# A change to a kernel

A Trainium2 kernel in raw Bass. Each change is traced through the code before it is run; then its result is given, and at the end why.

## The inputs

From the reference program:

~~~python
D_MODEL = 1024
BATCH = 1
SEQ = 256
DEPTH = 2
N_MIXERS = 2
HEAD_DIM = 64
MEM_LEN = 256
MEM_HEADS = 4
MEM_WIDTH = MEM_HEADS * HEAD_DIM
MIX_WIDTH = D_MODEL - MEM_WIDTH
CONV_WIDTH = 31
MOBA_HEADS = MIX_WIDTH // HEAD_DIM
MOBA_BLOCK = 256
MOBA_TOPK = 3
Q_CHUNK = 64
N_GROUPS = 4
EXPERTS_PER_GROUP = 8
EXPERT_TOPK = 2
D_EXPERT = 512
LN_EPS = 1e-5
DEEPNORM_ALPHA = (2 * DEPTH) ** 0.25
DEEPNORM_BETA = (8 * DEPTH) ** -0.25
N_CONV_LAYERS = (DEPTH + 1) // 2
N_MOBA_LAYERS = DEPTH // 2
ROPE_THETA = 10000.0
NORM_EPS = 1e-6
Q_BLOCK = 128
BIG = 1e9
NSA_HEADS = 8
NSA_KV_GROUPS = 2
NSA_HEADS_PER_GROUP = NSA_HEADS // NSA_KV_GROUPS
CMP_BLOCK = 32
CMP_STRIDE = 16
CMP_HIDDEN = 256
SLC_BLOCK = 64
SLC_TOPK = 16
WINDOW = 512
NSA_WIDTH = NSA_HEADS * HEAD_DIM
NSA_KV_WIDTH = NSA_KV_GROUPS * HEAD_DIM
DIFF_HEADS = 4
DIFF_QK_WIDTH = DIFF_HEADS * 2 * HEAD_DIM
DIFF_V_DIM = 2 * HEAD_DIM
DIFF_WIDTH = DIFF_HEADS * DIFF_V_DIM
SGU_CHUNK = 128
SGU_GROUPS = 4
SGU_WIDTH = 512
def setup_inputs(seed=0):
    out = dict(first_inputs(seed))
    for name, value in second_inputs(seed + 1).items():
        if name != "x":
            out[name + "_2"] = value
    return out
def setup_inputs(seed=0):
    import zlib
    import numpy as np
    out = dict(_drawn_inputs(seed))
    spreads = {}
    factors = {'conv_ln_g': 5.135,
     'conv_ln_b': 3.993,
     'b_rg': 7.473,
     'b_re': 5.455,
     'cmp_pos_k_2': 34.195,
     'cmp_pos_v_2': 3.013,
     'diff_lk1_2': 5.392,
     'diff_lk2_2': 22.432,
     'sgu_norm_2': 7.36,
     'b_merge_2': 8.0,
     'diff_subln_2': 2.715}
    for name, (base, spread) in spreads.items():
        noise = np.random.default_rng([zlib.crc32(name.encode()), seed]).standard_normal(out[name].shape)
        drawn = base * np.exp(spread * noise) if base else spread * noise
        out[name] = __import__('jax').numpy.asarray(drawn.astype(out[name].dtype))
    for name, factor in factors.items():
        out[name] = (out[name] * factor).astype(out[name].dtype)
    return out
~~~

## The kernel

This version passes the check below. Parts that the changes do not touch are left out, as marked.

~~~python
import math
import numpy as np
import concourse.bass as bass
from concourse import mybir
from collections import namedtuple
from contextlib import ExitStack
F = mybir.dt.float32
FR = mybir.dt.float32r
I32 = mybir.dt.int32
ACT = mybir.ActivationFunctionType
ALU = mybir.AluOpType
AX = mybir.AxisListType
# ... lines 13 to 15 left out
UNIT = 4096
# ... lines 17 to 46 left out
    at, cols = {}, []
    k = 0
    for name, a in c.items():
        at[name] = (k, a.shape[1])
# ... lines 51 to 53 left out
class Paper:
    def then_inc(self, sem, by=1):
        return self
# ... lines 57 to 61 left out
class Seq:
# ... lines 63 to 71 left out
    def at(self, *key):
        return 0 if self.known is None else self.known[key]
    def has(self, *key):
        return self.known is not None and key in self.known
    def wait_ge(self, sem, value):
        if value > self.seen.get(id(sem), 0):
            self.e.wait_ge(sem, value)
            self.seen[id(sem)] = value
    def own(self, but=0):
        self.wait_ge(self.done, self.n - but)
class Unit:
    def __init__(self, src, a, n, slot, halves=1):
        self.src, self.halves, self.slot = src, halves, slot
        self.before, slot.unit, self.freed, self.after = slot.unit, self, None, None
# ... lines 86 to 88 left out
        for h in range(halves):
            slot.loads[h] += 1
            self.nth.append(slot.loads[h])
class Slot:
    def __init__(self, ap, *landed):
        self.ap, self.landed, self.loads, self.unit = ap, landed, [0, 0], None
class Piece:
    def __init__(self, k, unit, ap, hi, lo, before):
        self.k, self.unit, self.ap, self.before = k, unit, ap, before
        a, n = ap.shape[1], ap.shape[2]
        self.a = a
        self.hi, self.lo = (t[:, 0:a * n].rearrange("p (a n) -> p a n", a=a) for t in (hi, lo))
class Job:
    def __init__(self, tag, q, k, causal, buf, gate=None, lam=None, heads=2):
        self.tag, self.q, self.k, self.causal, self.heads = tag, q, k, causal, heads
        self.gate, self.lam = gate, lam
        self.before, self.value, self.need, self.need_a, self.banks, self.turns = None, None, None, None, None, None
        self.P, self.PT, self.sm, self.nm, self.r4 = buf
    def keys(self, t):
        return 128 * (t + 1) if self.causal else 256
def bc_mid(a, k):
    return a.unsqueeze(1).broadcast_to([a.shape[0], k, a.shape[1]])
def bc_end(a, k):
    return a.unsqueeze(len(a.shape)).broadcast_to([*a.shape, k])
def major(w, n0, n1):
    return w.rearrange("(p c) n -> p c n", p=128)[:, :, n0:n1]
def rows(w, n0, n1):
    return w.rearrange("(c p) n -> p c n", p=128)[:, :, n0:n1]
def two(a):
    return a.rearrange("p (t d) -> p t d", t=2)
def eights(a):
    return a[:, 0:2048].rearrange("p (c t) -> p c t", c=8)
def program(nc, I, out):
    const_at, const_np = constants()
    with ExitStack() as ctx:
        def sem(name):
            return ctx.enter_context(nc.semaphore(name))
        def sb(name, n, dt=F, of=ctx):
            return of.enter_context(nc.sbuf_tensor(name, [128, n], dt))
        def scope(*spec):
# ... lines 129 to 135 stand in the diff
        OVER = ("hot", "hotw", "rows", "rowsin", "g0in", "g0", "g1in", "g1", "u0in", "u0", "u1in", "u1", "silu", "gated",
                "turn", "turned", "d0in", "d0", "d1in", "d1", "y", "back", "added", "rolled", "next")
# ... lines 138 to 147 stand in the diff
        RB = sb("RB", 144)[:, :].rearrange("p (l k n) -> p l k n", l=2, k=2)
        GF = sb("GF", 32)[:, :].rearrange("p (l k c) -> p l k c", l=2, k=2)
        GN = sb("GN", 32)[:, :].rearrange("p (l k c) -> p l k c", l=2, k=2)
        W2 = sb("W2", 512)
        CS = sb("CS", 512)
        FLAG = sb("FLAG", 2, I32)
        NLAM = sb("NLAM", 2)[:, :]
        COS, SIN = CS[:, 0:256], CS[:, 256:512]
        ps = ctx.enter_context(nc.psum_tensor("ps", [128, 8, 512], F))
        banks = [ps[:, i, :] for i in range(8)]
        def C(name):
            k, n = const_at[name]
            return CST[:, k:k + n]
        places = {}
# ... lines 162 to 168 stand in the diff
            return SM[:, k:k + n]
        loads, pieces, feeds = [], [], {}
        turn = [0]
        into = dict(ring=ring)
        def begin(name, pool):
            feeds[name] = [len(pieces), 0]
            into.update(name=name, pool=pool)
        def unit(src, a, n, halves=1):
            u = Unit(src, a, n, into["ring"][turn[0] % len(into["ring"])], halves)
            turn[0] += 1
            loads.extend((u, h) for h in range(u.halves))
            return u
        def cut(u, ap):
            pool = into["pool"]
            hi, lo, before = pool.pop(0)
            pieces.append(Piece(len(pieces), u, ap, hi, lo, before))
            pool.append((hi, lo, pieces[-1]))
            feeds[into["name"]][1] += 1
            u.freed = [(1, ("lo", pieces[-1].k))]
        def dense(src, a, n, by="n"):
            u = unit(src, a, n)
            if a * n <= 2048:
                parts = [u.ap]
            elif by == "a":
                k = (a + 1) // 2
                parts = [u.ap[:, 0:k], u.ap[:, k:a]]
            else:
                parts = [u.ap[:, :, 0:256], u.ap[:, :, 256:n]]
            for ap in parts:
                cut(u, ap)
        def wide(w, lo, hi, by="n"):
            for n in range(lo, hi, 512):
                dense(major(w, n, min(n + 512, hi)), 8, min(512, hi - n), by)
        with ExitStack() as b1:
            GB, MK, MV = (sb(x, n, F, b1) for x, n in (("GB", 2048), ("MK", 1024), ("MV", 512)))
# ... lines 204 to 206 left out
            MIX, MOE = [], []
            for l in range(2):
                AR, XH, XL, YH, YL, *W = scope((f"ARm{l}", 11144, F), *[(f"{x}m{l}", 2048, FR) for x in ("XH", "XL", "YH", "YL")],
                                               *[(f"W{x}m{l}{i}", 2048, FR) for x in "HL" for i in range(2)])
                MIX.append((W, (eights(XH), eights(XL)), (YH, YL), AR))
                begin(f"mix{l}", [(W[i], W[2 + i], None) for i in range(2)])
                if l == 0:
                    kv = unit(major(I["w_mem_kv"], 0, 512), 8, 512, 2)
                    for n in (0, 256):
                        cut(kv, kv.ap[:, :, n:n + 256])
                    w = I["conv_w_in"][0]
                    wide(w, 1536, 1792)
                    both = [unit(major(w, n, n + 512), 8, 512) for n in (0, 768)]
                    for n in (0, 256):
                        for u in both:
                            cut(u, u.ap[:, :, n:n + 256])
                    wide(w, 512, 768)
                    wide(w, 1280, 1536)
                else:
                    w = I["moba_w_in"][0]
                    for n in (2304, 512, 1280, 2048):
                        wide(w, n, n + 256)
                    qkv = [unit(major(w, n, n + 512), 8, 512) for n in (0, 768, 1536)]
                    for n in (0, 256):
                        for u in qkv:
                            cut(u, u.ap[:, :, n:n + 256])
                if l == 0:
                    for n in range(0, 1024, 512):
                        dense(rows(I["w_o"][l], n, n + 512), 8, 512)
                else:
                    both = [unit(rows(I["w_o"][l], n, n + 512), 8, 512) for n in (0, 512)]
# ... lines 238 to 250 stand in the diff
                for n, (pair, q) in enumerate(order):
                    us = []
                    for x in range(2):
                        e = (l, (2 * pair + x) // 8, (2 * pair + x) % 8)
                        if q < 2:
                            src = major(I[("w_gate", "w_up")[q]][e], 0, 512), 8, 512
                        else:
                            src = I["w_down"][e].rearrange("(p c) n -> p c n", p=128), 4, 1024
                        u = Unit(*src, slots[0], 2 if n == 4 or n > 45 else 1)
                        if slots[0] in extra:
                            u.after = (l, extra.index(slots[0]))
                        slots.append(slots.pop(0))
                        u.freed = [(0, ("moe", l, pair, q, h)) for h in range(2)]
                        us.append(u)
                    loads.extend((u, h) for h in range(us[0].halves) for u in us)
                    MU[pair][q] = us
                _, XP = scope((f"over{l}", 5632, F), (f"XP{l}", 2048, F))
                MOE.append((t, MU, two(XP[:, :])))
        CV = [sb(f"C{x}{i}", 2048, FR) for x in "HL" for i in range(2)]
        CV = [(CV[i], CV[2 + i], None) for i in range(2)]
        XTHL = sb("XTHL", 4096, FR)[:, :].rearrange("p (c t) -> p c t", c=8)
        XT = XTHL[:, :, 0:256], XTHL[:, :, 256:512]
        NG1 = sb("NG1", 1024)[:, :]
        DR = sb("DR", 256)[:, :].rearrange("p (t m) -> p t m", t=2)
        B2, RAWS = [], []
        k = turn[0] % 4
        into["ring"], WORK = (ring[k:] + ring[:k])[0:3], (ring[k:] + ring[:k])[3].ap
        turn[0] = 0
        for l in range(2):
            with ExitStack() as m:
                O2 = [sb(f"{x}{l}", 3072, FR, m) for x in ("OH", "OL")]
# ... lines 282 to 286 left out
            w = I["w_in_2"][l]
# ... lines 288 to 290 left out
            for k, n in enumerate(("cmp_k_w1_2", "cmp_v_w1_2")):
                u = unit(I[n][l].rearrange("(j p) n -> p j n", p=128), 16, 256)
# ... lines 293 to 300 left out
            for br in range(3):
                for h in range(2):
                    k = 1024 * br + 512 * h
                    wide(I["w_merge_2"][l], k, k + 512)
                    dense(rows(I["w_branch_%s_2" % "abc"[br]][l], 512 * h, 512 * h + 512), 4, 512)
            for n in range(0, 1024, 512):
                dense(rows(I["w_out_2"][l], n, n + 512), 8, 512, "a")
            begin(f"ffn{l}", CV)
            for n in range(0, D_FF, 512):
                for w in ("w_ffn1_2", "w_ffn3_2"):
                    wide(I[w][l], n, min(n + 512, D_FF))
            w2 = rows(I["w_ffn2_2"][l], 0, 1024)
# ... lines 313 to 319 left out
        def take(key, i=None):
            if i is None:
# ... lines 322 to 324 left out
            if last is not None:
                assert a.known is None or a.has(*last) or v.has(*last), last
# ... lines 327 to 514 left out
        def v_normed(j):
# ... lines 516 to 519 left out
            if j.gate is not None:
                v.own()
                v.e.tensor_tensor(rt, rt, j.gate, ALU.mult).then_inc(dve_done, v.put())
            if j.lam is not None:
                v.own()
                v.e.tensor_scalar(rt[:, :, 1], rt[:, :, 1], j.lam, None, ALU.mult).then_inc(dve_done, v.put())
            v.own()
            for t in range(2):
                ks = j.keys(t)
                if j.lam is not None:
# ... lines 530 to 538 left out
            if j.lam is not None:
# ... lines 540 to 610 left out
                if i:
                    fill(i)
                if i + 2 < n:
                    v_max(jobs[i + 2], range(k - 2, 2))
                if i:
                    out(jobs[i - 1])
        def a_attend(jobs, out=nothing, fill=nothing, begun=False):
            n = len(jobs)
            if not begun:
                a_exp(jobs[0])
            fill(0)
            for i in range(n + 1):
                if i:
                    a_turned(jobs[i - 1])
                if i + 1 < n:
                    a_exp(jobs[i + 1])
                if i:
                    fill(i)
                    out(jobs[i - 1])
        def chain(jobs, value, n=3):
            for i, j in enumerate(jobs):
                j.before, j.value = jobs[i - 2] if i > 1 else None, value[i]
                j.banks, j.turns = (2 * i % n, (2 * i + 1) % n), n
            return jobs
        def buffers(P, PT):
            return [(P[i], PT[i], small(f"sum{i}", 4), small(f"max{i}", 4), small(f"inv{i}", 4)) for i in range(2)]
        def mix_area(l, k, n):
            return MIX[l][3][:, k:k + n]
        MEM = two(mix_area(0, 0, 2048))
        DW = mix_area(0, 9396, 186)
        VR, PR, DWR = mix_area(0, 2048, 128), mix_area(0, 2176, 128), mix_area(0, 2304, 768)
# ... lines 642 to 683 stand in the diff
            def mem_ready(t):
                p.wait_ge(cst_in, 16)
                p.wait_ge(mem_in[t], 16)
            def x_ready(t):
                p.wait_ge(x_in, 16)
            p_transposed("mem", MEM, mem_ready)
            pc = p_piece("mix0", 0)
            p.wait_ge(dve_done, v.at("mem", 1, 4))
            for j in range(2):
                p_feat(("mk", j), pc, j * 128, ms)
            p_transposed("x0", X, x_ready)
            pc = p_piece("mix0", 1)
            for t in range(2):
                p_toks(("mv", t), pc, t, ms)
            b = take(("vec", 0))
            p.wait_ge(vec_in, VEC_IN)
            p.e.transpose(b[:, 0:68], VR[0:68, :], C("ident")[0:68, 0:68])
            p.e.transpose(b[:, 68:132], PR[0:64, :], C("ident")[0:64, 0:64]).then_inc(pe_done, p.put("vec", 0))
            b = take(("vec", 1))
            for j in range(6):
                m = p.e.transpose(b[:, j * 31:j * 31 + 31], DWR[0:31, j * 128:j * 128 + 128], C("ident")[0:31, 0:31])
            m.then_inc(pe_done, p.put("vec", 1))
        def act_memory():
            a.wait_ge(cst_in, 16)
            a.e.activation(EYE, C("ident"), ACT.Copy).then_inc(act_done, a.put())
            a.e.activation(UNSEEN, C("madd"), ACT.Copy).then_inc(act_done, a.put())
# ... lines 710 to 715 stand in the diff
                a.wait_ge(pe_done, p.at("mv", t))
                a.e.activation(MV[:, t, :], tile("mv", t)[:, 0:256], ACT.Copy).then_inc(act_done, a.put("mv", t))
        def dve_memory():
            v_transposed("mem", ms)
            v_next("mix0", 0)
            for j in range(2):
                b = tile("mk", j)
                v.wait_ge(pe_done, p.at("mk", j))
                v.wait_ge(pool_done, g.at("zero mk"))
                v.e.tensor_copy(MK[0:64, j, 0, :], b[0:64, 0:256])
                v.e.tensor_copy(MK[64:128, j, 1, :], b[64:128, 0:256]).then_inc(dve_done, v.put("mk", j))
            v_transposed("x0", MIX[0][1])
            v_next("mix0", 1)
            v.wait_ge(pe_done, p.at("vec", 0))
            v.e.tensor_copy(VT[:, 0:132], tile("vec", 0)[:, 0:132]).then_inc(dve_done, v.put("vec", 0))
            v.wait_ge(pe_done, p.at("vec", 1))
            v.e.tensor_copy(DW, tile("vec", 1)[:, 0:186]).then_inc(dve_done, v.put("vec", 1))
        def dve_router():
            b = mix_area(0, 6836, 288).rearrange("p (c n) -> p c n", c=8)
            v.wait_ge(route_in, ROUTE_IN)
            for l in range(2):
                w = WR[:, 288 * l:288 * l + 288].rearrange("p (c n) -> p c n", c=8)
                v.own()
                v.e.tensor_tensor(b, w, bc_end(GF[:, l, 1, :], 36), ALU.mult).then_inc(dve_done, v.put())
                v.own()
                v.e.tensor_tensor(w, w, bc_end(GF[:, l, 0, :], 36), ALU.mult).then_inc(dve_done, v.put("router", l))
                v.e.reduce_sum(RB[:, l, 1, :], b.rearrange("p c n -> p n c"), AX.X).then_inc(dve_done, v.put())
                v.own()
                v.e.reduce_sum(RB[:, l, 0, :], w.rearrange("p c n -> p n c"),
                               AX.X).then_inc(dve_done, v.put("router parts"))
        def dve_router_sums():
# ... lines 747 to 749 left out
            v.e.tensor_tensor(RB[:, :, 1, :], rb[:, :, 1, :], BR[:, :].rearrange("p (l n) -> p l n", l=2),
# ... lines 751 to 807 left out
        def pe_conv():
            p.wait_ge(dve_done, v.at("x0", 1, 4))
            for s, n in enumerate(U_ORDER):
# ... lines 811 to 815 left out
            for n, (k, j) in enumerate(pe_taps):
# ... lines 817 to 837 left out
            for n, j in enumerate(SUMS):
# ... lines 839 to 844 left out
        def act_conv():
            def diag(n):
# ... lines 847 to 849 left out
                a.wait_ge(dve_done, v.at("vec", 1))
                a.e.activation(DG[:, n % 8, :], C("ident"), ACT.Identity,
                               scale=DWJ[:, j, k:k + 1]).then_inc(act_done, a.put("tap", n))
            for s, n in enumerate(U_ORDER):
# ... lines 854 to 873 left out
            load_gb(I["ln1_g"][0], I["ln1_b"][0])
# ... lines 875 to 880 left out
            for n, j in enumerate(SUMS):
# ... lines 882 to 898 left out
        def dve_conv():
# ... lines 900 to 921 left out
            for s, n in enumerate(U_ORDER):
# ... lines 923 to 944 left out
            for n, (k, j) in enumerate(taps_c):
# ... lines 946 to 1000 left out
        for i, part in enumerate((6, 7, 4, 5, 0, 1, 2, 3)):
            moba_jobs[i].part = part
            moba_jobs[i].need, moba_jobs[i].need_a = (("k", i - 2), ("q", i - 2)) if i > 1 else (None, ("qm", i))
        def pe_moba():
# ... lines 1005 to 1020 left out
            for i in range(8):
                if i < 6:
                    for n, q in enumerate("qk"):
# ... lines 1024 to 1042 left out
        def act_moba():
# ... lines 1044 to 1049 left out
            load_gb(I["ln1_g"][1], I["ln1_b"][1])
# ... lines 1051 to 1126 left out
        def pe_conv_out():
            ys = tuple(eights(t) for t in MIX[0][2])
            for i, (n, t) in enumerate(WO_BEGUN):
# ... lines 1130 to 1149 left out
        def pe_logits(l, t):
            m = moes[l]
            b = take(("logits", l, t))
            for c in range(8):
                if c % 4 == 0:
                    p.wait_ge(act_done, a.at(f"xt{l}", t, c))
                i = p.e.matmul(b[0:36, 0:128], m.wr[:, c, :], m.XT[:, c, t * 128:t * 128 + 128], start=c == 0, stop=c == 7)
# ... lines 1157 to 1236 left out
        for l in range(2):
            m = Moe()
            t, m.units, XP = MOE[l]
# ... lines 1240 to 1255 left out
            m.wr = WR[:, 288 * l:288 * l + 288].rearrange("p (c n) -> p c n", c=8)
# ... lines 1257 to 1272 left out
            assert k + 256 <= 3072
# ... lines 1274 to 1422 left out
        def dve_gather(l, q):
            m = moes[l]
            for c in (0, 4):
                b = tile("xg", l, q, c).rearrange("p (k s) -> p k s", k=2)
                v.wait_ge(pe_done, p.at("xg", l, q, c))
                for k in range(2):
                    v.e.tensor_scalar(m.XG[:, c + k, :], b[:, k, :], GF[:, l, 0, c + k:c + k + 1],
                                      GF[:, l, 1, c + k:c + k + 1], ALU.mult, ALU.add).then_inc(dve_done, v.put("xg", l, q, c))
# ... lines 1431 to 1438 left out
        def act_gather(l, q):
            m = moes[l]
            for c in (2, 6):
                b = tile("xg", l, q, c).rearrange("p (k s) -> p k s", k=2)
                a.wait_ge(pe_done, p.at("xg", l, q, c))
                for k in range(2):
                    a.e.activation(m.XG[:, c + k, :], b[:, k, :], ACT.Identity, bias=GF[:, l, 1, c + k:c + k + 1],
                                   scale=GF[:, l, 0, c + k:c + k + 1]).then_inc(act_done, a.put("xg", l, q, c))
# ... lines 1447 to 1469 left out
            a.e.activation(m.H, tile("up", l, pair, 0), ACT.Silu).then_inc(act_done, a.put("up", l, pair, 0))
# ... lines 1471 to 1474 left out
            v.e.tensor_tensor(m.H, m.H, tile("up", l, pair, 1), ALU.mult).then_inc(dve_done, v.put("up", l, pair, 1))
# ... lines 1476 to 1500 left out
        def pe_last_down(l):
            m = moes[l]
            bs = [[take(("down", l, pair, n), i) for n, i in enumerate(ii)] for pair, ii in ((14, (B_Y0, B_Y1)), (15, (B_G, B_U)))]
# ... lines 1504 to 1600 left out
        def dve_moe(l):
# ... lines 1602 to 1625 left out
                    dve_hot_weights(l, pair // 2 + 1)
                dve_up(l, pair)
                if 0 < pair < 15:
                    dve_back(l, pair - 1, 0)
                if more:
                    dve_gather(l, pair // 2 + 1)
                dve_turn(l, pair)
                if 0 < pair < 15:
                    dve_back(l, pair - 1, 1)
                if more:
                    dve_places(l, pair // 2 + 1)
                if pair < 14:
                    dve_down(l, pair)
                if l == 0 and pair == 3:
                    dve_angles()
            some = over_flag(v, l)
            dve_down(l, 14)
            dve_back(l, 14, 0)
            dve_back(l, 14, 1)
            dve_down(l, 15, (0,))
            dve_down(l, 15, (1,))
            dve_back(l, 15, 0)
            dve_back_stats(0, 0)
            dve_back_stats(1, 0)
            dve_back(l, 15, 1)
            for t in range(2):
                dve_back_stats(t, 1)
            v.own()
            v.name("moe sum", l)
            dve_over(l, some)
            for t in range(2):
# ... lines 1657 to 1679 stand in the diff
            v.own()
            for l in range(2):
                v.e.tensor_scalar(NLAM[:, l:l + 1], NLAM[:, l:l + 1], -(0.8 - 0.6 * math.exp(-0.3 * l)), None,
                                  ALU.add).then_inc(dve_done, v.put())
            ang, kk = SIN, COS
            v.own()
            v.e.tensor_copy(ang, COS.bitcast(I32)).then_inc(dve_done, v.put())
            v.own()
            v.e.tensor_scalar(ang, ang, C("freq"), None, ALU.mult).then_inc(dve_done, v.put())
            v.own()
            v.e.tensor_scalar(kk, ang, 1.0 / (2 * math.pi), 12582912.0, ALU.mult, ALU.add).then_inc(dve_done, v.put())
            v.own()
            v.e.tensor_scalar(kk, kk, -12582912.0, None, ALU.add).then_inc(dve_done, v.put())
            c1 = 6.28125
            c2 = float(np.float32(np.round((2 * math.pi - c1) * 2 ** 20) / 2 ** 20))
            c3 = float(np.float32(2 * math.pi - c1 - c2))
            for c in (c1, c2, c3):
                v.own()
                v.e.scalar_tensor_tensor(ang, kk, -c, ang, ALU.mult, ALU.add).then_inc(dve_done, v.put())
            pi = float(np.nextafter(np.float32(math.pi), np.float32(0)))
            v.own()
            v.e.tensor_scalar(ang, ang, pi, -pi, ALU.min, ALU.max).then_inc(dve_done, v.put())
            v.own()
            v.e.tensor_scalar(kk, ang, math.pi / 2, -2 * math.pi, ALU.is_gt, ALU.mult).then_inc(dve_done, v.put())
            v.own()
            v.e.scalar_tensor_tensor(kk, ang, math.pi / 2, kk, ALU.add, ALU.add).then_inc(dve_done, v.put())
            v.own()
            v.e.tensor_scalar(kk, kk, pi, -pi, ALU.min, ALU.max).then_inc(dve_done, v.put("angles"))
        def act_angles():
            a.wait_ge(dve_done, v.at("lam", 1))
            a.e.activation(small("lam e", 4), small("lam", 4), ACT.Exp).then_inc(act_done, a.put("lam"))
            a.wait_ge(dve_done, v.at("angles"))
            a.e.activation(COS, COS, ACT.Sin).then_inc(act_done, a.put())
            a.e.activation(SIN, SIN, ACT.Sin).then_inc(act_done, a.put("angles"))
# ... lines 1714 to 1719 left out
        for l in range(2):
# ... lines 1721 to 1728 left out
            o.gate, o.up, o.down = (I[w][l].rearrange("g e (p c) n -> (g e) p c n", p=128)
                                    for w in ("w_gate", "w_up", "w_down"))
            overs.append(o)
        def over_flag(s, l):
            s.wait_ge(dve_done, v.at("flag", l))
            return None if s.known is None else s.e.value_load(FLAG[0:1, l:l + 1], min_val=0, max_val=1)
# ... lines 1735 to 1738 left out
        def pe_over(l, some):
            o, m = overs[l], moes[l]
            if p.known is None:
# ... lines 1742 to 1784 left out
        def act_over(l, some):
# ... lines 1786 to 1788 left out
            if a.known is None:
# ... lines 1790 to 1817 left out
        def dve_over(l, some):
            o, m = overs[l], moes[l]
            if v.known is None:
# ... lines 1821 to 1826 left out
            with e.If(some > 0):
                over_ready(e, l)
                for r in range(2):
# ... lines 1830 to 1834 left out
                    with e.Fori(0, 32) as i:
# ... lines 1836 to 1843 left out
                        for c in range(8):
                            e.tensor_scalar(o.XF[:, c, :], banks[c // 4][:, (c % 4) * 128:(c % 4) * 128 + 128],
                                            GF[:, l, 0, c:c + 1], GF[:, l, 1, c:c + 1], ALU.mult, ALU.add)
# ... lines 1847 to 1877 left out
            v.own()
            v.e.scalar_tensor_tensor(s, mv[:, 0:1], mv[:, 0:1], mv[:, 1:2], ALU.mult, ALU.add).then_inc(dve_done, v.put())
            v.own()
            v.e.tensor_scalar(r, s, 1.0, 1e-6, ALU.mult, ALU.add).then_inc(dve_done, v.put("var", tag, t))
        def v_scale(tag, t):
            r = small(f"sd{t}", 1)
            v.wait_ge(act_done, a.at("sd", tag, t))
            v.e.reciprocal(r, r).then_inc(dve_done, v.put())
            v.own()
            v.e.tensor_scalar(DR[:, t, :], C("ident"), r, None, ALU.mult).then_inc(dve_done, v.put("scale", tag, t))
        def p_folded(tag, t):
            sv = X[:, t, :].rearrange("p (d c) -> p c d", c=8)
            for c in range(8):
                k = c - c % 2
                b = tile(tag, k) if t or c % 2 else take((tag, k))
                p.wait_ge(dve_done, v.at("scale", tag, t))
                n = 256 * (c % 2) + 128 * t
                m = p.e.matmul(b[:, n:n + 128], sv[:, c, :], DR[:, t, :], start=True, stop=True)
                if t and c % 2:
                    m.then_inc(pe_done, p.put(tag, k))
        def a_folded(tag, l, k):
            for c0 in range(0, 8, 2):
                a.wait_ge(pe_done, p.at(tag, c0))
                for c in (c0, c0 + 1):
                    a.e.activation(XT[0][:, c, :], tile(tag, c0)[:, 256 * (c % 2):256 * (c % 2) + 256], ACT.Identity, bias=0.0,
                                   scale=GN[:, l, k, c:c + 1]).then_inc(act_done, a.put("hi", tag, c0))
        def v_folded(tag, l, k):
            for c0 in range(0, 8, 2):
                v.wait_ge(act_done, a.at("hi", tag, c0))
                for c in (c0, c0 + 1):
                    v.e.scalar_tensor_tensor(XT[1][:, c, :], tile(tag, c0)[:, 256 * (c % 2):256 * (c % 2) + 256],
# ... lines 1909 to 1914 stand in the diff
                a.e.activation(moes[1].J, X[:, t, :], ACT.Square, bias=0.0, scale=1.0,
                               accum_out=small(f"ss{t}", 1)).then_inc(act_done, a.put("ss", t))
                r = small(f"ms{t}", 1)
                a.wait_ge(dve_done, v.at("var", "begin", t))
                a.e.activation(r, r, ACT.Sqrt).then_inc(act_done, a.put("sd", "begin", t))
            ended(a, "moe", 1)
            a_next("in0", -1)
        def dve_begin(t):
            r = small(f"ms{t}", 1)
            v.wait_ge(act_done, a.at("ss", t))
            v.own()
            v.e.tensor_scalar(r, small(f"ss{t}", 1), 1.0 / 1024, 1e-6, ALU.mult,
                              ALU.add).then_inc(dve_done, v.put("var", "begin", t))
            v.wait_ge(act_done, a.at("sd", "begin", t))
            v.e.reciprocal(r, r).then_inc(dve_done, v.put())
            v.own()
            v.e.tensor_scalar(DR[:, t, :], C("ident"), r, None, ALU.mult).then_inc(dve_done, v.put("scale", "begin", t))
        AREA = [B2[l][1] for l in range(2)]
        def ab(l, k, n):
            return AREA[l][:, k - 3072:k - 3072 + n]
        def pair_buffers(l, last):
            P = [ab(l, 3072 + 1024 * i, 1024).rearrange("p (t h k) -> p t h k", t=2, h=2) for i in range(2)]
            PT = [ab(l, k, 1024).rearrange("p (h k t) -> p h k t", h=2, k=2) for k in (5120, last)]
            return buffers(P, PT)
        B_OUT, B_FILL, B_ROPE = 5, 6, 7
        class Nsa:
            pass
        nsas = []
        for l in range(2):
            n = Nsa()
            n.QR = ab(l, 8192, 1024).rearrange("p (j t) -> p j t", j=4)
# ... lines 1946 to 1963 left out
            n.w2 = [W2[:, 256 * l + 128 * k:256 * l + 128 * k + 128].rearrange("p (c d) -> p c d", c=2) for k in range(2)]
# ... lines 1965 to 1985 left out
        def v_rope(key, raw, dst, tmp, *name):
# ... lines 1987 to 1991 left out
            v.e.tensor_tensor(side(tmp), side(tile(*key)[:, 0:256 * n]), bc_mid(SIN, n),
                              ALU.mult).then_inc(dve_done, v.put(*key))
            v.e.tensor_tensor(side(dst), side(raw), bc_mid(COS, n), ALU.mult).then_inc(dve_done, v.put())
# ... lines 1995 to 2048 left out
                    b = tile("no", l, j.j)
# ... lines 2050 to 2236 left out
                    v_halves(hi, lo, tile("no", l, j.j)[:, 0:256]).then_inc(dve_done, v.put("no", l, j.j))
# ... lines 2238 to 2312 left out
        for l in range(2):
# ... lines 2314 to 2322 left out
            d.jobs = [Job(("diff", l, j), d.QQ[:, j, :], d.KP[:, j], True, buf[j % 2], lam=NLAM[:, l:l + 1], heads=1)
# ... lines 2324 to 2353 left out
        def dve_diff_in(l, i):
            d, f = diffs[l], f"in{l}"
            if i:
# ... lines 2357 to 2359 left out
                else:
                    v.wait_ge(pe_done, p.at("dqk rope", l, q))
                    v.own()
                    v.e.tensor_tensor(d.TMP, tile("dqk rope", l, q)[:, 0:256], SIN,
                                      ALU.mult).then_inc(dve_done, v.put("dqk rope", l, q))
                    v.e.tensor_tensor(d.TMP2, d.RAW[q % 2], COS, ALU.mult).then_inc(dve_done, v.put())
# ... lines 2366 to 2383 left out
        def act_diff(l):
            d, s = diffs[l], sgus[l]
            a.wait_ge(pe_done, p.at("no", l, 3))
            a.e.dma_start(s.WG, I["sgu_w_2"][l].rearrange("g t s -> t g s")).then_inc(sgu_in, 16)
            a.e.dma_start(s.BS, I["sgu_b_2"][l].rearrange("g t -> (g t)").partition_broadcast(128)).then_inc(sgu_in, 16)
            a.e.dma_start(s.NG, I["sgu_norm_2"][l].partition_broadcast(128)).then_inc(sgu_in, 16)
# ... lines 2390 to 2704 left out
        def pe_ffn(l):
            f, w = f"ffn{l}", ffns[l]
            i = 0
            for n, m in enumerate(HALVES):
# ... lines 2709 to 2738 left out
        def act_ffn(l):
            f, w = f"ffn{l}", ffns[l]
            if l:
                a.e.dma_start(NG1, I["final_norm_2"].partition_broadcast(128)).then_inc(gain_in, 16)
            a_folded(f"merge norm{l}", l, 1)
            i = c = 0
            for n, m in enumerate(HALVES):
# ... lines 2746 to 2784 left out
        def dve_ffn(l):
# ... lines 2786 to 2788 left out
            for n, m in enumerate(HALVES):
# ... lines 2790 to 2849 left out
        def act_gb(l):
            a.wait_ge(dve_done, v.at("tokens", l))
            landed(a, moes[l].units[15][2][1], 1)
            load_gb(I["ln2_g"][l], I["ln2_b"][l])
        def act_all():
            a_first_loads()
            act_memory()
            act_conv()
            act_out(0)
            act_moe(0)
            act_moba()
            act_out(1)
            act_moe(1)
            act_begin()
            for l in range(2):
                act_nsa(l)
                act_diff(l)
                act_merge(l)
                act_ffn(l)
        def dve_all():
            dve_memory()
            dve_conv()
            dve_out(0)
            dve_moe(0)
            dve_moba()
            dve_out(1)
            dve_moe(1)
            dve_begin(1)
            v_next("in0", -1)
            for l in range(2):
                dve_nsa(l)
                dve_diff(l)
# ... lines 2882 to 2891 stand in the diff
            for l in range(2):
                pool_nsa(l)
                pool_merge(l)
        def sp_all():
            after = {(l, i): (("wo0", 3, 1), ("wo1", 1, 1))[l] if i else (("u", 11), ("v", 2, 1))[l] for l in range(2)
                     for i in range(4)}
            for k, (u, h) in enumerate(loads):
                y_first_loads(k)
                part = u.parts[h]
                if u.before:
                    ends = u.before.freed
                    for engine, key in ends if u.halves == 1 else [ends[min(h, len(ends) - 1)]]:
                        if engine:
                            y.wait_ge(dve_done, v.at(*key))
                        else:
                            y.wait_ge(pe_done, p.at(*key))
                elif u.after is not None:
                    y.wait_ge(pe_done, p.at(*after[u.after]))
                y.e.dma_start(u.ap[:, part], u.src[:, part]).then_inc(u.slot.landed[h], 16)
            for t in range(2):
                y.wait_ge(dve_done, v.at("final", t))
                y.e.dma_start(out[0, 128 * t:128 * t + 128, :], X[:, t, :]).then_inc(out_done, 16)
            y.wait_ge(out_done, 32)
        def start_over(known):
            nonlocal p, a, v, g, y
            tile_in.clear()
            held.clear()
            spun[0] = 0
            p, a, v, g = (Seq(done, k) for done, k in zip((pe_done, act_done, dve_done, pool_done), known))
            y = Seq(None, {})
        start_over([None] * 4)
        pe_all()
        act_all()
        dve_all()
        pool_all()
        start_over([s.names for s in (p, a, v, g)])
        block = ctx.enter_context(nc.Block())
        @block.tensor
        def _(e):
            p.e = e
            pe_all()
        @block.scalar
        def _(e):
            a.e = e
            act_all()
        @block.vector
        def _(e):
            v.e = e
            dve_all()
        @block.gpsimd
        def _(e):
            g.e = e
            pool_all()
        @block.sync
        def _(e):
            y.e = e
            sp_all()
NAMES = ["x", "mem", "w_mem_kv", "conv_w_in", "conv_dw_w", "conv_dw_b", "conv_ln_g", "conv_ln_b", "moba_w_in", "w_o",
         "ln1_g", "ln1_b", "w_rg", "b_rg", "w_re", "b_re", "w_gate", "w_up", "w_down", "ln2_g", "ln2_b",
         "positions_2", "attn_norm_2", "w_in_2", "cmp_pos_k_2", "cmp_k_w1_2", "cmp_k_w2_2", "cmp_pos_v_2",
         "cmp_v_w1_2", "cmp_v_w2_2", "diff_lq1_2", "diff_lk1_2", "diff_lq2_2", "diff_lk2_2", "diff_subln_2",
         "sgu_norm_2", "sgu_w_2", "sgu_b_2", "w_branch_a_2", "w_branch_b_2", "w_branch_c_2", "w_merge_2",
         "b_merge_2", "w_out_2", "ffn_norm_2", "w_ffn1_2", "w_ffn3_2", "w_ffn2_2", "final_norm_2"]
# ... lines 2955 to 2961 stand in the diff
        arrays[f"in_{name}"] = a
        aps[name] = nc.dram_tensor(f"in_{name}", a.shape, mybir.dt.from_np(a.dtype), kind="ExternalInput").ap()
    out = nc.dram_tensor("out_x", (1, T, D), F, kind="ExternalOutput").ap()
    program(nc, aps, out)
    r = run_bass_kernel_spmd(nc, [arrays], core_ids=[0])
    return r.results[0]["out_x"]
~~~

## The check

Each version is built for the chip and then run in the instruction-level simulator with its race detector on. The run must end, and the outputs must be finite and agree with the reference within bounds. A version can fail by a data race, a semaphore race, a deadlock, NaN or inf, wrong values, a read of memory that it has not written, or a refusal by the build. The simulator fills memory that was never written with NaN and refuses most reads of bytes that still belong to an earlier tile. The race detector takes semaphore waits and drains, with what follows from them, as order. Queue order serves between TensorE's matmuls and transposes, except in the row-tile case below; on another engine it does not order a compute instruction's write after an earlier compute instruction's read, whatever the distance. It also counts as data races, when nothing orders them, two engines on one PSUM bank and 32-partition quadrant, reads included; two matmuls from different row tiles of one tiling mode into one bank and quadrant; and two Pool instructions in which different Q7 cores both read or both write the same 16 partitions, the cores being counted from each operand's start partition. A wait on an engine's compute instruction covers its earlier compute instructions. Most reads of SBUF or PSUM bytes last written under another tensor's name are refused, padding included.

## Change 1, to the kernel above

~~~diff
--- before.py
+++ after.py
@@ -129,7 +129,8 @@
             with ExitStack() as s2:
                 return [sb(name, n, dt, s2) for name, n, dt in spec]
         pe_done, act_done, dve_done, pool_done = (sem(x + "_done") for x in ("pe", "act", "dve", "pool"))
-        cst_in, x_in, vec_in, route_in = (sem(x + "_in") for x in ("cst", "x", "vec", "route"))
+        cst_in, x_in, vec_in, route_in, late_in = (sem(x + "_in") for x in ("cst", "x", "vec", "route", "late"))
+        pos_in = sem("pos_in")
         mem_in = [sem(f"mem{t}_in") for t in range(2)]
         gb_in, lam_in, gain_in, sgu_in = (sem(x + "_in") for x in ("gb", "lam", "gain", "sgu"))
         out_done, over_own = sem("out_done"), sem("over_own")
@@ -138,10 +139,11 @@
         over = {x: sem("over_" + x) for x in OVER}
         ring = [Slot(sb(f"ring{i}", UNIT)[:, :], sem(f"ring{i}_in"), sem(f"ring{i}_in2")) for i in range(4)]
         extra = [Slot(None, sem(f"extra{i}_in"), sem(f"extra{i}_in2")) for i in range(4)]
+        ninth = Slot(sb("ninth", UNIT)[:, :], sem("ninth_in"), sem("ninth_in2"))
         X = two(sb("X", 2048)[:, :])
         CST = sb("CST", const_np.shape[1])
         EYE, MASK, UNSEEN = (sb(x, n, FR)[:, :] for x, n in (("EYE", 128), ("MASK", 128), ("UNSEEN", 64)))
-        SM = sb("SM", 384)
+        SM = sb("SM", 352)
         VT = sb("VT", 132)
         WR = sb("WR", 2 * 8 * 36)
         BR = sb("BR", 72)
@@ -162,7 +164,7 @@
         def small(name, n):
             if name not in places:
                 k = sum(m for _, m in places.values())
-                assert k + n <= 384, "SM is full"
+                assert k + n <= 352, "SM is full"
                 places[name] = (k, n)
             k, m = places[name]
             assert n <= m, name
@@ -238,13 +240,14 @@
                     for c in (4, 0):
                         for u in both:
                             cut(u, u.ap[:, c:c + 4, :])
+                wo_last = loads[-1][0]
                 t = scope((f"XHe{l}", 2048, FR), (f"XLe{l}", 2048, FR), (f"Ge{l}", 512, FR), (f"CTe{l}", 1024, FR),
                           (f"YHe{l}", 1024, FR), (f"YLe{l}", 1024, FR), (f"ARM{l}", 3464, F),
                           *[(f"rx{l}{i}", UNIT, F) for i in range(4)])
                 for i, s in enumerate(extra):
                     s.ap, s.unit = t[7 + i][:, :], None
                 k = turn[0] % 4
-                slots = extra[:1] + ring[k:] + ring[:k] + extra[1:]
+                slots = [ninth] + extra[:1] + ring[k:] + ring[:k] + extra[1:]
                 MU = [[None] * 3 for _ in range(16)]
                 order = [(pair, q) for pair in range(14) for q in range(3)]
                 order += [(14, 0), (14, 1), (15, 0), (15, 1), (14, 2), (15, 2)]
@@ -642,42 +645,53 @@
         def load_gb(gain, bias):
             a.e.dma_start(GB[:, 0, :], gain.partition_broadcast(128)).then_inc(gb_in, 16)
             a.e.dma_start(GB[:, 1, :], bias.partition_broadcast(128)).then_inc(gb_in, 16)
+        VEC_IN, ROUTE_IN, LATE_IN, LAM_IN = 16 * 8, 16 * 12, 16 * 8, 16 * 8
         def a_first_loads():
             a.e.dma_start(CST[:, :], I["cst"]).then_inc(cst_in, 16)
+            for k, name in enumerate(("conv_dw_b", "conv_ln_g", "conv_ln_b")):
+                a.e.dma_start(VR[6 * k:6 * k + 6, :], I[name].rearrange("a (j p) -> (a j) p", p=128)).then_inc(vec_in, 16)
+            a.e.dma_start(VR[18:66, :], I["b_merge_2"].rearrange("l (j p) -> (l j) p", p=128)).then_inc(vec_in, 16)
+            a.e.dma_start(VR[66:68, :], I["diff_subln_2"]).then_inc(vec_in, 16)
+            for k, name in enumerate(("cmp_pos_k_2", "cmp_pos_v_2")):
+                a.e.dma_start(PR[32 * k:32 * k + 32, :],
+                              I[name].rearrange("l (j i) d -> (l j) (i d)", i=2)).then_inc(vec_in, 16)
+            a.e.dma_start(DWR[0:31, :], I["conv_dw_w"][0]).then_inc(vec_in, 16)
+        def a_route_loads():
+            for l in range(2):
+                wr = WR[:, 288 * l:288 * l + 288].rearrange("p (c n) -> p c n", c=8)
+                a.e.dma_start(wr[:, :, 0:4], major(I["w_rg"][l], 0, 4)).then_inc(route_in, 16)
+                a.e.dma_start(wr[:, :, 4:36], major(I["w_re"][l], 0, 32)).then_inc(route_in, 16)
+                a.e.dma_start(BR[:, 36 * l:36 * l + 4], I["b_rg"][l].partition_broadcast(128)).then_inc(route_in, 16)
+                a.e.dma_start(BR[:, 36 * l + 4:36 * l + 36],
+                              I["b_re"][l].partition_broadcast(128)).then_inc(route_in, 16)
+                for k, name in enumerate(("ln1_g", "ln1_b")):
+                    a.e.dma_start(GF[:, l, k, :], I[name][l].rearrange("(p c) -> p c", c=8)).then_inc(route_in, 16)
         def y_first_loads(k):
             if k == 0:
                 for t in range(2):
                     y.e.dma_start(MEM[:, t, :], I["mem"][0, 128 * t:128 * t + 128, :]).then_inc(mem_in[t], 16)
             if k == loads[0][0].halves:
                 y.e.dma_start(X, I["x"][0].rearrange("(t p) d -> p t d", p=128)).then_inc(x_in, 16)
-        VEC_IN = 16 * 8
-        ROUTE_IN = 16 * 20
-        def g_first_loads():
-            for k, name in enumerate(("conv_dw_b", "conv_ln_g", "conv_ln_b")):
-                g.e.dma_start(VR[6 * k:6 * k + 6, :], I[name].rearrange("a (j p) -> (a j) p", p=128)).then_inc(vec_in, 16)
-            g.e.dma_start(VR[18:66, :], I["b_merge_2"].rearrange("l (j p) -> (l j) p", p=128)).then_inc(vec_in, 16)
-            g.e.dma_start(VR[66:68, :], I["diff_subln_2"]).then_inc(vec_in, 16)
-            for k, name in enumerate(("cmp_pos_k_2", "cmp_pos_v_2")):
-                g.e.dma_start(PR[32 * k:32 * k + 32, :],
-                              I[name].rearrange("l (j i) d -> (l j) (i d)", i=2)).then_inc(vec_in, 16)
-            g.e.dma_start(DWR[0:31, :], I["conv_dw_w"][0]).then_inc(vec_in, 16)
-        def g_route_loads():
-            g.wait_ge(x_in, 16)
+            if k == 5:
+                y_lam_loads()
+            if loads[k][0].after == (0, 1):
+                y.wait_ge(dve_done, v.at("lam", 1))
+                y.e.dma_start(COS.bitcast(I32), I["positions_2"][0].partition_broadcast(128)).then_inc(pos_in, 16)
+            if loads[k][0] is wo_last:
+                y_late_loads()
+        def y_lam_loads():
             for l in range(2):
-                wr = WR[:, 288 * l:288 * l + 288].rearrange("p (c n) -> p c n", c=8)
-                g.e.dma_start(wr[:, :, 0:4], major(I["w_rg"][l], 0, 4)).then_inc(route_in, 16)
-                g.e.dma_start(wr[:, :, 4:36], major(I["w_re"][l], 0, 32)).then_inc(route_in, 16)
-                g.e.dma_start(BR[:, 36 * l:36 * l + 4], I["b_rg"][l].partition_broadcast(128)).then_inc(route_in, 16)
-                g.e.dma_start(BR[:, 36 * l + 4:36 * l + 36],
-                              I["b_re"][l].partition_broadcast(128)).then_inc(route_in, 16)
-                for k, name in enumerate(("ln1_g", "ln1_b")):
-                    g.e.dma_start(GF[:, l, k, :], I[name][l].rearrange("(p c) -> p c", c=8)).then_inc(route_in, 16)
+                for k, name in enumerate(("diff_lq1_2", "diff_lk1_2", "diff_lq2_2", "diff_lk2_2")):
+                    n = 256 * l + 64 * k
+                    y.e.dma_start(CS[:, n:n + 64], I[name][l].partition_broadcast(128)).then_inc(lam_in, 16)
+        def y_late_loads():
+            for l in range(2):
                 for k, name in enumerate(("attn_norm_2", "ffn_norm_2")):
-                    g.e.dma_start(GN[:, l, k, :], I[name][l].rearrange("(p c) -> p c", c=8)).then_inc(route_in, 16)
+                    y.e.dma_start(GN[:, l, k, :], I[name][l].rearrange("(p c) -> p c", c=8)).then_inc(late_in, 16)
                 for k, name in enumerate(("cmp_k_w2_2", "cmp_v_w2_2")):
                     n = 256 * l + 128 * k
-                    g.e.dma_start(W2[:, n:n + 128].rearrange("p (c d) -> p c d", c=2),
-                                  I[name][l].rearrange("(c p) d -> p c d", p=128)).then_inc(route_in, 16)
+                    y.e.dma_start(W2[:, n:n + 128].rearrange("p (c d) -> p c d", c=2),
+                                  I[name][l].rearrange("(c p) d -> p c d", p=128)).then_inc(late_in, 16)
         HP = mix_area(0, 3584, 1716).rearrange("p (j t) -> p j t", j=6)
         ms = tuple(eights(t) for t in MIX[0][2])
         def pe_memory():
@@ -710,6 +724,8 @@
             a.e.activation(MASK, C("before"), ACT.Copy, scale=NEG).then_inc(act_done, a.put("mask"))
             a_transposed("mem", ms)
             a_next("mix0", 0)
+            a.wait_ge(x_in, 16)
+            a_route_loads()
             a_transposed("x0", MIX[0][1])
             a_next("mix0", 1)
             for t in range(2):
@@ -1657,23 +1673,14 @@
                 v_layer_norm(f"ln2 {l}", t, 32 * (2 * l + 2), 2, X, dve_begin if l and t else None)
                 v.name("moe out", l, t)
             v.name("end", "moe", l)
-        def pool_angles():
-            for l in range(2):
-                if l:
-                    g.wait_ge(dve_done, v.at("lam", 0))
-                else:
-                    g.wait_ge(pe_done, p.at("u", 2))
-                for k, name in enumerate(("diff_lq1_2", "diff_lk1_2", "diff_lq2_2", "diff_lk2_2")):
-                    g.e.dma_start(SIN[:, 64 * k:64 * k + 64], I[name][l].partition_broadcast(128)).then_inc(lam_in, 16)
-            g.e.dma_start(COS.bitcast(I32), I["positions_2"][0].partition_broadcast(128)).then_inc(lam_in, 16)
         def dve_lam(l):
-            lv = SIN.rearrange("p (k q d) -> p k q d", k=2, q=2)
-            v.wait_ge(lam_in, 16 * (9 if l else 4))
+            lv = CS[:, 256 * l:256 * l + 256].rearrange("p (k q d) -> p k q d", k=2, q=2)
+            v.wait_ge(lam_in, LAM_IN)
             v.e.tensor_tensor(lv[:, :, 0, :], lv[:, :, 0, :], lv[:, :, 1, :], ALU.mult).then_inc(dve_done, v.put())
             v.own()
             v.e.reduce_sum(small("lam", 4)[:, 2 * l:2 * l + 2], lv[:, :, 0, :], AX.X).then_inc(dve_done, v.put("lam", l))
         def dve_angles():
-            v.wait_ge(lam_in, 16 * 9)
+            v.wait_ge(pos_in, 16)
             l4 = small("lam e", 4).rearrange("p (l k) -> p l k", k=2)
             v.wait_ge(act_done, a.at("lam"))
             v.e.tensor_tensor(NLAM, l4[:, :, 1], l4[:, :, 0], ALU.subtract).then_inc(dve_done, v.put())
@@ -1909,6 +1916,7 @@
                                              GN[:, l, k, c:c + 1], XT[0][:, c, :].bitcast(F), ALU.mult,
                                              ALU.subtract).then_inc(dve_done, v.put(tag, c0))
         def act_begin():
+            a.wait_ge(late_in, LATE_IN)
             for t in range(2):
                 a.wait_ge(dve_done, v.at("moe out", 1, t))
                 a.own()
@@ -2882,10 +2890,7 @@
                 dve_merge(l)
                 dve_ffn(l)
         def pool_all():
-            g_first_loads()
             pool_memory()
-            g_route_loads()
-            pool_angles()
             pool_out(0)
             pool_moba()
             pool_out(1)
@@ -2955,7 +2960,7 @@
 def kernel(**inputs):
     import concourse.bacc as bacc
     from concourse.bass_utils import run_bass_kernel_spmd
-    nc = bacc.Bacc("TRN2", target_bir_lowering=False, num_devices=1)
+    nc = bacc.Bacc("TRN2", target_bir_lowering=False, num_devices=1, dynamic_dma_scratch_size=256)
     arrays, aps = {}, {}
     for name in NAMES + ["cst"]:
         a = constants()[1] if name == "cst" else np.ascontiguousarray(inputs[name])
~~~

### Trace

**Step 1, hunks in order.**
- Semaphores: `late_in` and `pos_in` added.
- Storage: a `ninth` slot of UNIT = 4096 floats (16 KiB per partition); `SM` shrinks from 384 to 352 columns, with its assert.
- Units: `wo_last` recorded; the MoE slot list becomes `[ninth] + extra[:1] + ring... + extra[1:]`, nine slots.
- Loads: vector and router loads move from Pool to ACT; `GN`, `W2`, lambda and position loads move to SP inside `y_first_loads`. ROUTE_IN goes from 16*20 to 16*12, with LATE_IN = LAM_IN = 16*8.
- ACT: `act_memory` waits `x_in`, then issues the router loads.
- Lambda: `pool_angles` goes; `dve_lam` reads `CS[:, 256*l:256*l+256]`; `dve_angles` waits `pos_in`, 16.
- `act_begin` waits `late_in`; `pool_all` loses three calls; the builder gets `dynamic_dma_scratch_size=256`.

**Step 2, space.** `ninth` adds 16384 bytes and `SM` gives back 128, so growth is 16256 bytes. The SBUF page of the Trainium skill puts the DMA descriptor scratch at 16 KiB per partition; a scratch of 256 bytes would return 16128, a net growth of 128 bytes. The full total cannot be formed, since many allocations are left out. Whether every `small` name fits in 352 columns, and whether Pool issues a DMA elsewhere, are also not shown.

**Step 3, the vector and router counts.** `a_first_loads`: three names, then b_merge, diff_subln, two cmp_pos and conv_dw_w give 8, which is VEC_IN. `a_route_loads`: per layer wr twice, BR twice, GF twice, so 12 in all, which is ROUTE_IN. Each wait is for the full total, so partial completions cannot satisfy it. `dve_router` waits `route_in` for all 192 before reading WR and GF. The DMAs are plain copies between DRAM and SBUF from ACT, with no cast, which HWDGE accepts. ACT waits `x_in`, and that load is issued by SP at `k == loads[0][0].halves` = 2, so SP needs to pass only the kv halves, whose slots have no earlier unit.

**Step 4, late loads.** Per layer there are two GN and two W2 loads: 8 in all, LATE_IN. `wo_last` is assigned in both trips of `for l`, so at run time it names the last unit of layer 1's w_o, built with halves 1: one match, one set of loads. `act_begin` waits all 128. `v_folded` reads GN only after `v.wait_ge`-ed ACT work (`act_done, a.at("hi", tag, c0)`), and that ACT work follows the `late_in` wait. GN is therefore covered. W2's readers are left out.

**Step 5, lambda loads.** `if k == 5` fires once. Eight DMAs fill CS[0:512] in 64-column pieces: layer 0 at 0..255 (COS's half), layer 1 at 256..511 (SIN's half). The old wait on PE `u` 2 vanishes; does anyone use CS before? CS is its own `sb` tensor, and the printed users are lambda, angles and rope, so nothing printed precedes these writes. `dve_lam` waits 128, the total. Its product and reduce stay inside its own half. Closed by `v.wait_ge(lam_in, LAM_IN)`.

**Step 6, the position load, first trip.** The line is `if loads[k][0].after == (0, 1)`, then a wait on `lam` 1 and a DMA of `positions_2` into COS with `pos_in` +16. A wait on DVE's `lam` 1 covers DVE's earlier reads of COS's half for layer 0, provided layer 0 is called before layer 1; that call site is left out. The first DMA is safe on that footing.

**Step 7, how many trips?** Which units carry `after == (0, 1)`? The code is `if slots[0] in extra: u.after = (l, extra.index(slots[0]))`, run for every MoE unit whose slot is an extra one, followed by `slots.append(slots.pop(0))`. It is not limited to a slot's first unit. In `sp_all` that never mattered, because `elif u.after is not None` is reached only when `u.before` is empty; the new test in `y_first_loads` has no such guard.

By hand for l = 0: slots are ninth 0, extra0 1, four ring slots 2 to 5, extra1 6, extra2 7, extra3 8. Units number 48 * 2 = 96, cycling modulo nine. Slot extra1 receives units 6, 15, 24, 33, 42, 51, 60, 69, 78, 87: ten units. Two halves apply only at n == 4 (units 8, 9) and n > 45 (units 92 up), so each of the ten is one load entry. The position DMA is thus issued ten times and `pos_in` climbs to 160. No printed line resets `after`; `Unit.__init__` sets it to None only before the assignment.

**Step 8, is the second DMA ordered after the first?** At unit 15 (n = 7, pair 2, up, x = 1) SP meets `y.wait_ge(dve_done, v.at("lam", 1))`, already seen by `Seq`, so no wait is emitted. Earlier SP waits between units 6 and 15 concern slot release: unit 14's slot held unit 5, pair 0's down weights. None concerns `pos_in`. The only printed wait on it is DVE's in `dve_angles`, called at `l == 0 and pair == 3`, whereas unit 15 carries weights for pair 2. SP cannot have an order through that DVE wait before issuing unit 15, since pair 2 has to run first. The DMA page of the Trainium skill says two DMAs through the same engine are not ordered and only the completion semaphore orders them. Two writes to the same COS bytes therefore have no order between them: a data race on every schedule.

**Step 9, a middle trip and the last.** Unit 33 (n = 16, pair 5) waits on weights of around pair 2, so its DMA is not ordered with the DVE lines at pair 3 that read `COS.bitcast(I32)` and write `kk = COS`. Unit 87 (n = 43, pair 14, up) comes late: it would put raw positions over finished cosines, with no later Sin to repair them, so rope would be wrong as well.

**Step 10, slot changes.** `ninth` starts with `unit` None, so layer 0's first unit has `before` None and `after` None, needing no wait: its buffer is private. Layer 1's first unit in it finds `before` from layer 0 and waits on its release. The `extra` slots have `s.unit` reset and so use `after`. These close.

**Step 11, weighing.** The repeated position load produces unordered writes to COS with certainty, at unit 15. The clobbered cosines follow from the same fault, later. Space is the unseen risk before it. The forecast is a data race on COS.

Verdict before the run: it fails with a data race (chance of passing: 5 in 100).

### Result

The version failed with a data race.

~~~text
RaceCondition: Single-core race (core 0)
WRITE(CS) without proper synchronization with prior op WRITE(CS) that updates pos_in to 16, but this WRITE only waited on pos_in >= 0. Both are SDMA packets (numbered per (queue, engine) ring, over the whole run, in the order their producers registered them): prior is packets on HWDGE queue of SP (qSPDynamicHW) engines 0,1,2,3,4,5,6,7,8,9,10,11,12,13,14,15 (#26 on engine 0); current is packets on HWDGE queue of SP (qSPDynamicHW) engines 0,1,2,3,4,5,6,7,8,9,10,11,12,13,14,15 (#38 on engine 0): same ring (engine 0), but no packet from #26 up to (not including) #38 carries DMB or WB, and a bit on [cut]
Prior Instruction I-18589 :  SP DMACopy out=[dt.int32@CS_set:[[512, 128], [1, 256]]] in=[dt.int32@in_positions_2_set:[[0, 128], [1, 256]]] queue=qSPDynamicHW mode=Copy oob_is_err=True cce_op=AluOpType.bypass single_packet=False ant_dge_precooked=True  update:S[pos_in]+=16
Current Instruction I-18608 :  SP DMACopy out=[dt.int32@CS_set:[[512, 128], [1, 256]]] in=[dt.int32@in_positions_2_set:[[0, 128], [1, 256]]] queue=qSPDynamicHW mode=Copy oob_is_err=True cce_op=AluOpType.bypass single_packet=False ant_dge_precooked=True  update:S[pos_in]+=16
~~~

## Trying a fix

Steps 7 and 8 found this fault. The message's prior op #26 and current op #38 are SP copies of positions_2 into CS, here the COS half; the prior raises pos_in to 16 and the current waited only on pos_in >= 0, matching units 6 and 15.

~~~diff
--- before.py
+++ after.py
@@ -675,5 +675,5 @@
             if k == 5:
                 y_lam_loads()
-            if loads[k][0].after == (0, 1):
+            if loads[k][0].after == (0, 1) and loads[k][0].before is None:
                 y.wait_ge(dve_done, v.at("lam", 1))
                 y.e.dma_start(COS.bitcast(I32), I["positions_2"][0].partition_broadcast(128)).then_inc(pos_in, 16)
~~~

Only unit 6 in extra1 has both `after == (0, 1)` and no `before`, and it has one half. One position load therefore remains, its 16 is the total that `dve_angles` waits for, and nothing later overwrites COS. The `k == 5` and `wo_last` tests already match once each. Space is unchanged. The remaining risk is a fault hidden behind the first one, in slot reuse or left-out readers of W2; a pass is likely. Chance of passing: 85 in 100.

The patched version passed the check.

The pass bears out that one position load, at unit 6, is enough for `dve_angles`; the version was not run on a chip. "nothing later overwrites COS" is false: `kk = COS` has `dve_angles` write it, and `act_angles` applies Sin in place. What holds in the printed lines is that no later DMA overwrites it. The patch cures the fault and gives up nothing: the load stays on SP, with no added wait.

## Why change 1 failed

The rule that decides the case is the DMA page's, which step 8 cites: a later write on the same ring is not ordered after an earlier write, so a wait on completion is needed. Before the change the marker was harmless, because `sp_all` consults `after` only under `elif`, when `u.before` is empty.

The two reported writes carry equal bytes, but a chip would be harmed (not run): by unit 87, SP has waited on pair 12's down matmuls, which should come after `dve_angles` at pair 3 (the PE lines that tie the two are left out), and raw positions then overwrite the `COS` data.

The trace in hindsight. Step 7 decided it, with step 8 supplying the missing order.

Step 9 is false in "waits on weights of around pair 2": unit 33's slot held unit 24, n = 12, so its release belongs to pair 4's gate. The position DMA also goes out before that wait, because `y_first_loads(k)` runs first; the last release SP has waited on is unit 23's, pair 3's down, for unit 32. The claim that this DMA is unordered with `dve_angles` at pair 3 fits that, since `dve_down` for pair 3 comes before `dve_angles` on DVE; the bodies of the PE and DVE down steps are left out.

The patched version issues one DMA that feeds `pos_in`.

Step 2's scratch figure and the `SM` limit, step 4's readers of `W2` and step 6's call order rested on unseen lines; the pass of the patched version settles them for the check only.

To carry over. When a one-time DMA is hung on a marker carried by queued loads, count how many entries carry that marker over the whole slot rotation, and whether the marker's older use had a guard that the new test lacks.
